# Two decoder blocks with gated linear attention, mLSTM, latent attention and feed-forward

A Trainium2 kernel in Tile, and a series of changes to it. Each change is traced through the code, then its result is given.

The kernel runs 1024 tokens through two blocks, with most large products done by `mm3` as three matmuls over high and low parts that `split` makes on ScalarE and VectorE. Matmuls write one-bank PSUM tiles (tags such as `big`, `y`, `tr`), and ScalarE or VectorE moves them to SBUF; larger intermediates go through DRAM scratch tensors on the `dma` queue. In the second block a software-pipelined loop runs `ml_out`, `ml_scores` and `ml_rows` on three successive token tiles, and after each part it advances the generator `units`, which fills in latent projections and gates. In `ml_scores` and `ml_out` of this version each PSUM tile takes 64-row matmuls from only one partition half. The framework derives semaphore waits from the reads and writes of tiles, and a tag's slot passes on when all accesses to its former tile are done.

## The inputs

The reference program's inputs, by name, type and shape:

~~~text
x: float32 [1, 1024, 1024]
norm_mix: float32 [1, 1024]
w_in: float32 [1, 1024, 5664]
w_decay_up_fwd: float32 [1, 16, 512]
b_decay_fwd: float32 [1, 512]
w_decay_up_bwd: float32 [1, 16, 512]
b_decay_bwd: float32 [1, 512]
gla_norm: float32 [1, 1024]
w_branch_gla: float32 [1, 1024, 1024]
w_pool_group: float32 [1, 4, 128, 256]
pool_scale: float32 [1, 1024]
w_out: float32 [1, 1024, 1024]
norm_ffn: float32 [1, 1024]
w_ffn_in: float32 [1, 1024, 5632]
w_ffn_out: float32 [1, 2816, 1024]
norm_final: float32 [1024]
positions_2: int32 [1, 1024]
norm_pre_mix_2: float32 [1, 1024]
w_in_2: float32 [1, 1024, 1960]
b_gates_2: float32 [1, 8]
conv_w_2: float32 [1, 4, 512]
conv_b_2: float32 [1, 512]
ml_head_norm_2: float32 [1, 512]
q_norm_2: float32 [1, 256]
w_uq_2: float32 [1, 256, 768]
kv_norm_2: float32 [1, 128]
w_ukv_2: float32 [1, 128, 1024]
w_out_2: float32 [1, 1024, 1024]
norm_post_mix_2: float32 [1, 1024]
norm_pre_mlp_2: float32 [1, 1024]
w_up_2: float32 [1, 1024, 4096]
w_down_2: float32 [1, 4096, 1024]
norm_post_mlp_2: float32 [1, 1024]
~~~

## The kernel

This version passes the check below. Parts that the changes do not touch are left out, as marked.

~~~python
from contextlib import ExitStack
import numpy as np
import concourse.bass as bass
import concourse.tile as tile
from concourse import mybir
from concourse._compat import with_exitstack
from concourse.masks import make_identity
F32 = mybir.dt.float32
F32R = mybir.dt.float32r
BF16 = mybir.dt.bfloat16
I32 = mybir.dt.int32
AF = mybir.ActivationFunctionType
ALU = mybir.AluOpType
AX = mybir.AxisListType
PSUM = bass.MemoryType.PSUM
DRAM = bass.MemoryType.DRAM
P = 128
S = 1024
D = 1024
NT = S // P
KD = D // P
HALF = 512
EPS = 1e-6
GH = 4
PANELS = (4, 3, 3, 8)
GLA_AHEAD = 800
OUT_AHEAD = 300
FW = 3
N_SR = sum(PANELS) - 16
FF = 2816
FF2 = 4096
@with_exitstack
def tile_blocks(ctx, tc, A, out):
    nc = tc.nc
    act, dve, pool, pe, dma = nc.scalar, nc.vector, nc.gpsimd, nc.tensor, nc.sync
    def open_pool(es, name, bufs=1, **kw):
        return es.enter_context(tc.tile_pool(name=name, bufs=bufs, reuse_waits="tile", **kw))
    uid = [0]
    def nm(base):
        uid[0] += 1
        return f"{base}{uid[0]}"
    def f(ap):
        return ap.bitcast(F32)
    const = ctx.enter_context(tc.tile_pool(name="const", bufs=1))
    up = ctx.enter_context(tc.tile_pool(name="up", bufs=1))
    psb = ctx.enter_context(tc.tile_pool(name="psb", bufs=4, space=PSUM))
    dram = ctx.enter_context(tc.tile_pool(name="dram", bufs=1, space=DRAM))
    W = {}
    wa = ctx.enter_context(tc.tile_pool(name="wa", bufs=1, reuse_waits="tile"))
    def open_w(nraw=0):
        es = ExitStack()
        W.update(b=open_pool(es, nm("wb")), nraw=nraw, es=es, turn=[])
    def w_either(shape, dtype, n):
        if not W["turn"]:
            W["turn"] = [0, 1, 1, 0]
        return (W["b"] if W["turn"].pop(0) else wa).tile(shape, dtype, tag="w", name=nm(n), bufs=3)
    def w_tile(shape, dtype, n):
        if not W["nraw"]:
            return w_either(shape, dtype, n)
        return wa.tile(shape, dtype, tag="w", name=nm(n), bufs=3)
    def raw_tile(shape, dtype, n):
        if not W["nraw"]:
            return w_either(shape, dtype, n)
        return W["b"].tile(shape, dtype, tag="raw", name=nm(n), bufs=W["nraw"])
    def psum_big(n):
        return psb.tile([P, 512], F32, tag="big", name=nm(n), bufs=4)
    ident = const.tile([P, P], F32, name="ident")
    make_identity(nc, ident)
    mhalf = const.tile([P, 8], F32, name="mhalf")
    pool.memset(mhalf, -0.5)
    def split(hl_hi, hl_lo, src):
        act.copy(out=hl_hi, in_=src)
        dve.tensor_sub(out=hl_lo, in0=src, in1=hl_hi)
    def load_w(segs, a, place=None):
# ... lines 75 to 83 left out
        return w
    def wview(w, k0, kn, c0, cn):
        return w[k0 * P:(k0 + kn) * P, c0:c0 + cn].rearrange("(k p) n -> p k n", p=P)
    def mm3(ps, pairs):
        n = len(pairs)
        for i, ((ah, al), (bh, bl)) in enumerate(pairs):
            pe.matmul(ps, ah, bh, start=(i == 0), stop=False)
            pe.matmul(ps, ah, bl, start=False, stop=False)
            pe.matmul(ps, al, bh, start=False, stop=(i == n - 1))
    def sbuf_u(n):
        return up.tile([P, 4, 2, HALF], F32R, tag="u", name=nm(n), bufs=6)
    def act_k(X, k, half, c0=0, cn=HALF):
        t = X[k // 4][half]
        return (t[:, k % 4, 0, c0:c0 + cn], t[:, k % 4, 1, c0:c0 + cn])
    def act_tok(X, k, t):
        return act_k(X, k, t // 4, (t % 4) * P, P)
    def panel(src, c0):
        return load_w([wview(src, 0, KD, c0, P)], KD)
    def fm_psum(w, X, half):
        ps = psum_big("psf")
        mm3(ps, [((w[:, 0, k], w[:, 1, k]), act_k(X, k, half)) for k in range(KD)])
        return ps
    def tok_weights(src, segs, a=4, place=None):
        return [load_w([wview(src, a * kg, a, c0, cn) for c0, cn in segs], a, place) for kg in range(KD // a)]
    def tok_psum(ps, X, t, ws):
        a = KD // len(ws)
        mm3(ps, [(act_tok(X, k, t), (ws[k // a][:, 0, k % a, :], ws[k // a][:, 1, k % a, :])) for k in range(KD)])
    def rstd_of(ss, n, width, out, tmp):
        dve.tensor_scalar(out=tmp, in0=ss, scalar1=1.0 / n, scalar2=EPS, op0=ALU.mult, op1=ALU.add)
        pool.tensor_tensor(out=out, in0=tmp, in1=mhalf[:, 0:width], op=ALU.pow)
    def norm_rows(tp, x, g, dst, junk):
        st = tp.tile([P, 4], F32, tag="st", name=nm("st"), bufs=4)
        act.activation(out=junk, in_=x, func=AF.Square, accum_out=st[:, 0:1])
        rstd_of(st[:, 0:1], D, 1, st[:, 2:3], st[:, 1:2])
        dve.scalar_tensor_tensor(out=dst, in0=x, scalar=st[:, 2:3], in1=g, op0=ALU.mult, op1=ALU.mult)
    def norm_add(tp, x, g, res, cuts=1, eng=pool):
        st = tp.tile([P, 4], F32, tag="st", name=nm("st"), bufs=4)
        xg = tp.tile([P, D], F32, tag="xn", name=nm("xg"), bufs=2)
        n = D // cuts
        cc = [slice(i * n, (i + 1) * n) for i in range(cuts)]
        for i, c in enumerate(cc):
            junk = tp.tile([P, D], BF16, tag="junk", name=nm("junk"), bufs=1)
# ... lines 126 to 133 left out
    def to_fm(pst, tag, xn, X, t):
        half, o = t // 4, (t % 4) * P
        for g in range(2):
            ps = pst.tile([P, 4, P], F32, tag=tag, name=nm("pt"))
            for j in range(4):
                k = 4 * g + j
                pe.transpose(ps[:, j, :], xn[:, k * P:(k + 1) * P], ident)
            d = X[g][half]
            split(d[:, :, 0, o:o + P], d[:, :, 1, o:o + P], ps)
    def bcast_row(tp_, src, n, tag, bufs=1):
        t = tp_.tile([P, n], F32, tag=tag, name=nm(tag), bufs=bufs)
        dma.dma_start(out=t, in_=src.partition_broadcast(P))
        return t
    x_tok = A["x"][0]
    w_in = A["w_in"][0]
    p_scr = dram.tile([2, GH, P, S], F32, name="p_scr")
    on_scr = dram.tile([D, S], F32, name="on_scr")
    ta_scr = dram.tile([D, S], F32, name="ta_scr")
    tb_scr = dram.tile([D, S], F32, name="tb_scr")
    sr_scr = dram.tile([D, S], F32, name="sr_scr")
    yb_scr = dram.tile([D, S], F32, name="yb_scr")
    rope_scr = dram.tile([P, S], F32, name="rope_scr")
    cn_scr = dram.tile([S, 448], F32, name="cn_scr")
    o_scr = dram.tile([S, 512], F32, name="o_scr")
    h_scr = dram.tile([S, 512], F32, name="h_scr")
    r_scr = dram.tile([4, 2, S], F32, name="r_scr")
    x1_scr = dram.tile([S, D], F32, name="x1_scr")
    f_scr = dram.tile([7, (FF // 256 - 2) * P, HALF], F32, name="f_scr")
    f2_scr = dram.tile([7, (FF2 // 256 - 2) * P, HALF], F32, name="f2_scr")
    fl_scr = dram.tile([512, S], F32, name="fl_scr")
    fl2_scr = dram.tile([512, S], F32, name="fl2_scr")
    x2_scr = dram.tile([S, D], F32, name="x2_scr")
    x3_scr = dram.tile([S, D], F32, name="x3_scr")
# ... lines 167 to 173 left out
    def load_x(t):
        xt = za.tile([P, D], F32, tag="xt", name=nm("xt"), bufs=4)
        dma.dma_start(out=xt, in_=x_tok[t * P:(t + 1) * P, :])
        return xt
    def v_weights(h):
        return tok_weights(w_in, [(1024 + 256 * h, 256)])
    v_un = {}
    def proj_v_tile(h, ws, t):
        if t == 0:
            v_un[h] = up.tile([P, NT, 2, 256], F32R, tag="u", name=nm("v"), bufs=6)
        ps = psum_big("psv")
        tok_psum(ps[:, 0:256], hT, t, ws)
        v = v_un[h][:, t]
        split(v[:, 0], v[:, 1], ps[:, 0:256])
# ... lines 188 to 192 left out
    bdec = const.tile([P, 2, GH], F32, name="bdec")
    wlr_raw = za.tile([P, KD, 32], F32, name="wlr_raw")
    wlr = za.tile([P, 2, KD, 3, 32], F32R, name="wlr")
    cmask = zb.tile([P, S + 64], F32, name="cmask")
    wraw = zb.tile([96, 2, HALF], F32, tag="a", name="wraw", bufs=1)
    wst = zb.tile([96, 2, HALF], F32R, name="wst")
    lrT = zb.tile([96, S], F32R, name="lrT")
# ... lines 200 to 212 left out
    for t in range(NT):
# ... lines 214 to 218 left out
        junk = za.tile([P, D], BF16, tag="junk", name=nm("junk"), bufs=1)
# ... lines 220 to 222 left out
        if t % 4 == 3:
            hf = t // 4
            c = slice(hf * HALF, (hf + 1) * HALF)
            ps = ps0.tile([P, 512], F32, tag="z", name=nm("pl"))
# ... lines 227 to 233 left out
    for h0 in range(0, GH, 2):
        items = [(h, d) for h in range(h0, h0 + 2) for d in (1, 0)]
        e4 = zb.tile([P, 4, S], F32, tag="e", name=nm("e"), bufs=1)
        a4 = zb.tile([P, 4, S], F32, tag="a", name=nm("a"), bufs=1)
        for i, (h, d) in enumerate(items):
            e, a = e4[:, i], a4[:, i]
            for hf in range(2):
                c = slice(hf * HALF, (hf + 1) * HALF)
                ps = ps0.tile([P, 512], F32, tag="z", name=nm("psz"))
# ... lines 243 to 256 left out
    def proj_qk(h):
        for d_, c0, tag, sc in ((q_t, 0, "q", float(P) ** -0.5), (k_t, 512, "k", 1.0)):
            w = panel(w_in, c0 + h * P)
            t = ga_.tile([P, S], F32, tag=tag, name=nm(tag), bufs=2)
            for hf in range(2):
                ps = fm_psum(w, hT, hf)
                act.activation(out=t[:, hf * HALF:(hf + 1) * HALF], in_=ps, func=AF.Copy, scale=sc)
                d_[h] = t
                yield
    def proj_head(h):
        yield from proj_qk(h)
        if h > 0:
            ws = v_weights(h)
            for t in range(NT):
                proj_v_tile(h, ws, t)
                yield
    def gate_panel(i):
# ... lines 274 to 276 left out
        for hf in range(2):
            ps = fm_psum(w, hT, hf)
            tt = ga_.tile([P, HALF], F32, tag="tg", name=nm("tg"), bufs=2)
# ... lines 280 to 282 left out
    def r_panel(j):
        w = panel(w_in, 2048 + j * P)
        for hf in range(2):
            ps = fm_psum(w, hT, hf)
            tt = ga_.tile([P, HALF], F32, tag="tg", name=nm("tr"), bufs=2)
            act.activation(out=tt, in_=ps, func=AF.Tanh, scale=0.5)
            dve.scalar_tensor_tensor(out=tt, in0=tt, scalar=1.0, in1=ps, op0=ALU.add, op1=ALU.mult)
            dma.dma_start(out=sr_scr[j * P:(j + 1) * P, hf * HALF:(hf + 1) * HALF], in_=tt)
            yield
# ... lines 292 to 297 left out
    def gla_prep(h, d, g):
        c = slice(g * 256, (g + 1) * 256)
        pv = gp.tile([P, 256], F32, tag="p", name=nm("p"), bufs=3)
# ... lines 301 to 303 left out
        e1 = gp.tile([P, 256], F32, tag="e1", name=nm("e1"), bufs=2)
        e2 = gp.tile([P, 256], F32, tag="e2", name=nm("e2"), bufs=2)
        e3 = gp.tile([P, 256], F32, tag="e3", name=nm("e3"), bufs=2)
# ... lines 307 to 316 left out
        qf = gp.tile([P, 2, 192], F32, tag="qf", name=nm("qf"), bufs=1)
        qhl = gp.tile([P, 2, 2, 192], F32R, tag="qhl", name=nm("qhl"), bufs=2)
# ... lines 319 to 327 left out
        kf = gp.tile([P, 256], F32, tag="kf", name=nm("kf"), bufs=1)
        khl = gp.tile([P, 2, 256], F32R, tag="khl", name=nm("khl"), bufs=2)
        pool.tensor_mul(out=kf, in0=k, in1=e2)
        split(khl[:, 0], khl[:, 1], kf)
        ks = gp.tile([P, 256], F32, tag="ks", name=nm("ks"), bufs=2)
        dve.tensor_mul(out=ks, in0=k, in1=e3)
        dve.tensor_mul(out=v3(ks)[:, :, first, :], in0=v3(ks)[:, :, first, :], in1=dec[:, :, second:second + 1].broadcast_to([P, 2, 64]))
        dt = gp.tile([P, 2], F32, tag="dt", name=nm("dt"), bufs=4)
        dve.tensor_mul(out=dt, in0=dec[:, :, 0], in1=dec[:, :, 1])
        ps = psm.tile([P, 512], F32, tag="tr", name=nm("pk"))
        for j in range(2):
            pe.transpose(ps[:, j * P:(j + 1) * P], ks[:, j * P:(j + 1) * P], ident)
        kt = gp.tile([P, 2, 256], F32R, tag="kt", name=nm("kt"), bufs=2)
        split(kt[:, 0], kt[:, 1], ps[:, 0:256])
        return qhl, khl, kt, dt
    def scores(ps, khl, qhl, j):
        o = slice(j * P, (j + 1) * P)
        mm3(ps[:, 0:192], [((khl[:, 0, o], khl[:, 1, o]), (qhl[:, 0, j], qhl[:, 1, j]))])
    def inter(qhl, j, st):
        return ((qhl[:, 0, j, 0:P], qhl[:, 1, j, 0:P]), (st[:, 0], st[:, 1]))
    selm = const.tile([P, P], F32, name="selm")
    pool.memset(selm, 1.0)
    pool.affine_select(out=selm, in_=selm, pattern=[[1, P]], compare_op=ALU.is_ge, fill=0.0, base=0, channel_multiplier=-1)
    selu = const.tile([P, P], mybir.dt.uint32, name="selu")
# ... lines 352 to 355 left out
    def gla_group(i):
# ... lines 357 to 362 left out
        for j in ((0, 1) if d == 0 else (1, 0)):
# ... lines 364 to 366 left out
            sc = psm.tile([P, 512], F32, tag="sc", name=nm("sc"))
            scores(sc, khl, qhl, j)
            if t != (NT - 1 if d == 0 else 0):
                pk = psm.tile([P, 512], F32, tag="kv", name=nm("kv"))
                mm3(pk[:, 0:256], [((kt[:, 0, j * P:(j + 1) * P], kt[:, 1, j * P:(j + 1) * P]), (v[:, 0], v[:, 1]))])
                Sn = gp.tile([P, 256], F32, tag="S", name=nm("S"), bufs=2)
# ... lines 373 to 376 left out
                Sh = gp.tile([P, 2, 256], F32R, tag="Sh", name=nm("Sh"), bufs=2)
                split(Sh[:, 0], Sh[:, 1], Sn)
                state[h, d] = (Sn, Sh)
            if d == 1:
                s_ = gp.tile([P, P], F32, tag="sb", name=nm("sb"), bufs=8)
# ... lines 382 to 384 left out
                if st is not None:
                    po = psm.tile([P, 512], F32, tag="o", name=nm("po"))
                    mm3(po[:, 0:256], [inter(qhl, j, st)])
                    o_ = gp.tile([P, 256], F32, tag="ob", name=nm("ob"), bufs=7)
                    act.copy(out=o_, in_=po[:, 0:256])
                    ob[h, t] = o_
            else:
# ... lines 392 to 395 left out
                sh = gp.tile([P, 2, P], F32R, tag="sh", name=nm("sh"), bufs=2)
                act.copy(out=sh[:, 0], in_=s_)
                pool.tensor_sub(out=sh[:, 1], in0=s_, in1=sh[:, 0])
                po = psm.tile([P, 512], F32, tag="o", name=nm("po"))
# ... lines 400 to 405 left out
    def gla_out(h, t, po, o_b):
        o_ = gp.tile([P, 256], F32, tag="on", name=nm("on"), bufs=2)
# ... lines 408 to 411 left out
        st = gp.tile([P, 4], F32, tag="gst", name=nm("gst"), bufs=4)
        jk = gp.tile([P, 256], BF16, tag="gj", name=nm("gj"), bufs=1)
# ... lines 414 to 416 left out
        ps = psm.tile([P, 512], F32, tag="tr", name=nm("pon"))
        for j in range(2):
            pe.transpose(ps[:, j * P:(j + 1) * P], o_[:, j * P:(j + 1) * P], ident)
        if t % 2 == 0:
            ostage[h] = gp.tile([P, 2, 256], F32, tag="os", name=nm("os"), bufs=2)
# ... lines 422 to 439 left out
    def psum_y(n):
        return ps2.tile([P, 512], F32, tag="y", name=nm(n), bufs=2)
# ... lines 442 to 444 left out
    gn = const.tile([P, 8], F32, name="gn")
    dma.dma_start(out=gn, in_=A["gla_norm"][0].rearrange("(k p) -> p k", p=P))
    dve.tensor_scalar(out=gn, in0=gn, scalar1=0.5, scalar2=None, op0=ALU.mult)
    psc = const.tile([P, 8], F32, name="psc")
    dma.dma_start(out=psc, in_=A["pool_scale"][0].rearrange("(k p) -> p k", p=P))
    edge = pp.tile([P, 4, 2, 8], F32, name="edge")
    dma.dma_start(out=edge, in_=A["pool_edge"].rearrange("g s e -> (g s e)").partition_broadcast(P))
    og = [[sbuf_u("og") for h in range(2)], [None, None]]
    wpr = pp.tile([P, 4, 256], F32, tag="pd", name="wpr", bufs=2)
    dma.dma_start(out=wpr, in_=A["w_pool_group"][0].rearrange("g k n -> k g n"))
    wpool = pp.tile([P, 2, 4, 256], F32R, name="wpool")
    split(wpool[:, 0], wpool[:, 1], wpr)
    def pool_group(g):
# ... lines 458 to 460 left out
        u = pp.tile([P, S + 16], F32, tag="pu", name=nm("pu"), bufs=1)
# ... lines 462 to 469 left out
        while step < win:
            n -= step
            dst = pp.tile([P, S + 16], F32, tag="pd", name=nm("pd"), bufs=2)
# ... lines 473 to 475 left out
        dve.tensor_mul(out=src[:, 0:8], in0=src[:, 0:8], in1=edge[:, g, 0, :])
        dve.tensor_mul(out=src[:, S - 8:S], in0=src[:, S - 8:S], in1=edge[:, g, 1, :])
        dve.scalar_tensor_tensor(out=src[:, 0:S], in0=src[:, 0:S], scalar=1.0 / win, in1=u[:, 8:8 + S], op0=ALU.mult, op1=ALU.subtract)
        pl = pp.tile([P, 2, S], F32R, tag="pl", name=nm("pl"), bufs=1)
        split(pl[:, 0], pl[:, 1], src[:, 0:S])
        return pl
    def pool_out(g, pl):
        for e in range(2):
            j = 2 * g + e
            tb = pp.tile([P, S], F32, tag="ptb", name=nm("ptb"), bufs=2)
            dma.dma_start(out=tb, in_=tb_scr[j * P:(j + 1) * P, :])
            pool.tensor_scalar(out=tb, in0=tb, scalar1=1.0, scalar2=psc[:, j:j + 1], op0=ALU.add, op1=ALU.mult)
            for hf in range(2):
                c = slice(hf * HALF, (hf + 1) * HALF)
                ps = psum_y("psp")
                mm3(ps, [((wpool[:, 0, g, e * P:(e + 1) * P], wpool[:, 1, g, e * P:(e + 1) * P]), (pl[:, 0, c], pl[:, 1, c]))])
                dve.tensor_mul(out=tb[:, c], in0=ps, in1=tb[:, c])
            dma.dma_start(out=yb_scr[j * P:(j + 1) * P, :], in_=tb)
    def gate_r(j):
        if j >= N_SR:
            w = panel(w_in, 2048 + j * P)
        on = tpp.tile([P, S], F32, tag="on", name=nm("on"), bufs=2)
        dma.dma_start(out=on, in_=on_scr[j * P:(j + 1) * P, :])
        for hf in range(2):
            c = slice(hf * HALF, (hf + 1) * HALF)
            tt = tpp.tile([P, HALF], F32, tag="tt", name=nm("tt"), bufs=3)
# ... lines 502 to 517 left out
    og[1] = [ogp.tile([P, 4, 2, HALF], F32R, tag="og", name=nm("og"), bufs=2) for h in range(2)]
# ... lines 519 to 521 left out
    for j in range(8):
        w = panel(A["w_branch_gla"][0], j * P)
        ta = tpp.tile([P, S], F32, tag="on", name=nm("ta"), bufs=2)
        dma.dma_start(out=ta, in_=ta_scr[j * P:(j + 1) * P, :])
        yb = ogp.tile([P, S], F32, tag="yb", name=nm("yb"), bufs=2)
# ... lines 527 to 544 left out
    for t in range(NT):
        xt = xps[t // 4].tile([P, D], F32, tag="x1", name=nm("x1"), bufs=4)
# ... lines 547 to 549 left out
    h2 = {}
    def out_proj(src, X, fn, last, ws=None):
        def quarter(qd, ws, t):
            ps = psum_big("pso")
            tok_psum(ps[:, 0:256], X, t, ws)
            fn(qd, t, ps[:, 0:256])
        for qd in range(2):
            ws = ws or tok_weights(src, [(qd * 256, 256)])
            for t in range(NT):
                quarter(qd, ws, t)
            ws = None
        wl = [tok_weights(src, [(qd * 256, 256)]) for qd in (2, 3)]
        stages = len(last)
        for t in range(NT + stages - 1):
# ... lines 564 to 569 left out
    def add_x1(qd, t, ps):
        c = slice(qd * 256, (qd + 1) * 256)
        dve.tensor_add(out=x1[t][:, c], in0=x1[t][:, c], in1=ps)
    def to_blocks(xn, B, t):
        if t == 0:
            B.update(B11=sbuf_u("b11"), B21=sbuf_u("b21"))
        if t == 4:
            B.update(B22=sbuf_u("b22"), T=up.tile([P, KD, HALF], F32, tag="u", name=nm("T"), bufs=6))
        o = (t % 4) * P
        c = slice(o, o + P)
        for g in range(2):
            ps = ps2.tile([P, 4, P], F32, tag="tr", name=nm("pt"))
            for j in range(4):
                k = 4 * g + j
                pe.transpose(ps[:, j, :], xn[:, k * P:(k + 1) * P], ident)
            if t < 4 or g == 1:
                d = B["B22" if t >= 4 else "B21" if g else "B11"]
                split(d[:, :, 0, c], d[:, :, 1, c], ps)
# ... lines 588 to 594 left out
    def norm_x1(t):
        dma.dma_start(out=x1_scr[t * P:(t + 1) * P, :], in_=x1[t])
        xns[t] = tpp.tile([P, D], F32, tag="xn", name=nm("xn"), bufs=2)
        norm_rows(tpp, x1[t], g_ffn, xns[t], xns[t])
    ropec = tpp.tile([P, 4], F32, name="ropec")
    dma.dma_start(out=ropec, in_=A["rope_c"])
    posi = tpp.tile([P, S], I32, tag="cy", name="posi", bufs=2)
    dma.dma_start(out=posi, in_=A["positions_2"].partition_broadcast(P))
    ang = tpp.tile([P, S], F32, tag="cy", name="ang", bufs=2)
    nn = tpp.tile([P, S], F32, tag="cy", name="nn", bufs=2)
# ... lines 605 to 607 left out
    MAGIC = 1.5 * 2.0 ** 23
    def cw(v, bits):
        m, e = np.frexp(v)
        return float(np.ldexp(np.floor(m * 2.0 ** bits), int(e) - bits))
# ... lines 612 to 629 left out
    PRE = 4
    UNITS = (("P1", "P2"), ("P5", "P6"), ("P3", "P7"), ("P4",))
    def wide_in(src, cols, B, consume, side):
# ... lines 633 to 635 left out
        fi4 = open_pool(es, nm("fi4"), side="right")
        raws, ts, X = {}, {}, {}
        def tmp(tag, bufs):
            return (fa if tag == "t" else fi).tile([P, HALF], F32, tag=tag, name=nm(tag), bufs=bufs)
        def load(i):
            W["turn"] = [i % 2]
            raws[i] = raw_tile([P, KD, 256], F32, "raw")
            (dma if i < PRE else act).dma_start(out=raws[i], in_=wview(src, 0, KD, cols[i], 256))
        def combos():
            b11, b21, b22, Tf = B["B11"], B["B21"], B["B22"], B["T"]
            T1, T2 = sbuf_u("T1"), sbuf_u("T2")
            for T, k in ((T1, 0), (T2, 4)):
                for j in range(4):
                    c = slice(j * P, (j + 1) * P)
                    split(T[:, :, 0, c], T[:, :, 1, c], Tf[:, k:k + 4, c])
            T3 = fi4.tile([P, 4, 2, HALF], F32R, name=nm("T3"))
            t4s = []
            for j in range(4):
                c = slice(j * P, (j + 1) * P)
                t3 = fi.tile([P, 4, P], F32, tag="c", name=nm("tf"), bufs=4)
                t4 = fi.tile([P, 4, P], F32, tag="g", name=nm("tf"), bufs=8)
                pool.tensor_sub(out=t3, in0=Tf[:, 4:8, c], in1=b11[:, :, 0, c])
                dve.tensor_sub(out=t3, in0=t3, in1=b11[:, :, 1, c])
                split(T3[:, :, 0, c], T3[:, :, 1, c], t3)
                pool.tensor_sub(out=t4, in0=b21[:, :, 0, c], in1=Tf[:, 4:8, c])
                dve.tensor_add(out=t4, in0=t4, in1=b21[:, :, 1, c])
                t4s.append(t4)
            T4 = sbuf_u("T4")
            for j in range(4):
                c = slice(j * P, (j + 1) * P)
                split(T4[:, :, 0, c], T4[:, :, 1, c], t4s[j])
            X.update(P1=b11, P2=b21, P3=b22, P4=T4, P5=T1, P6=T2, P7=T3)
        sums = {}
        def operands(i, u):
            raw = raws[i]
            a11, a12, a21, a22 = (raw[:, 4 * k:4 * k + 4, m * P:(m + 1) * P] for m, k in ((0, 0), (0, 1), (1, 0), (1, 1)))
            n = 4 * len(UNITS[u])
            if u in (1, 2):
                v = fi.tile([P, KD, P], F32, tag="s", name=nm("s"), bufs=2)
# ... lines 675 to 681 left out
            else:
                v = raw[:, :, 0:P] if u == 0 else a22
            W["turn"] = [(i + u + (u > 0 and i < PRE)) % 2]
            w = w_tile([P, 2, n, P], F32R, "wo")
            split(w[:, 0], w[:, 1], v)
            return w
        def product(i, p, w, e):
# ... lines 689 to 691 left out
            mm3(ps, prs)
            if p == "P1" or p == "P5":
                t = ts[p, i] = tmp("t", 7)
                act.copy(out=t, in_=ps)
# ... lines 696 to 720 left out
        X.update(P1=B["B11"], P2=B["B21"])
        seq = [(i, 0) for i in range(PRE)] + [(i, u) for i in range(len(cols)) for u in range(4) if u or i >= PRE]
        ops = {}
        LEAD = 2
        for n in range(len(seq) + LEAD):
            if n == PRE:
                combos()
            if n < len(seq):
                i, u = seq[n]
                if i not in raws:
                    load(i)
                if u == 2 and i + 1 < len(cols) and i + 1 not in raws:
                    load(i + 1)
                ops[i, u] = operands(i, u)
# ... lines 735 to 740 left out
    OUT_ORDER = ("P1", "P5", "P6", "P4", "P7", "P3", "P2")
# ... lines 742 to 746 left out
        def put(p, x):
            dma.dma_start(out=scr[OUT_ORDER.index(p), j * P:(j + 1) * P, :], in_=x)
# ... lines 749 to 781 left out
    def wide_out(src, scr, last_scr, n_tiles, groups, turns, init, tail):
        eo, el = ExitStack(), ExitStack()
        accb = open_pool(eo, nm("accb"), side="right")
        XB = accb.tile([P, 4, D], F32, name=nm("XB"))
        acc = open_pool(eo, nm("acc"), side="right")
        XA = acc.tile([P, 4, D], F32, name=nm("XA"))
        accl = open_pool(el, nm("accl"), side="right")
        a7 = accl.tile([P, 4, HALF], F32, name=nm("a7"))
# ... lines 790 to 794 left out
        def rows(j, n, e):
            t = raw_tile([P, n, D], F32, "or")
            dma.dma_start(out=t, in_=src[2 * j * P:2 * (j + n) * P, :].rearrange("(k e p) n -> e p k n", e=2, p=P)[e])
            return t
        G = {}
        def operand(gi, p, si):
            j, q = subs[gi][si]
            g = G.setdefault((gi, si), {})
            w = up.tile([P, 2, q, 2, HALF], F32R, tag="u", name=nm("op"), bufs=6)
            o = [(w[:, i, :, 0], w[:, i, :, 1]) for i in range(2)]
            def factor(j, n, place):
                t = place([P, n, HALF])
                dma.dma_start(out=t, in_=scr[OUT_ORDER.index(p), j * P:(j + n) * P, :].rearrange("(k p) n -> p k n", p=P))
                return t
# ... lines 809 to 814 left out
            else:
                a = factor(j, q, lambda s_: accl.tile(s_, F32, tag="ar", name=nm("ar"), bufs=4))
# ... lines 817 to 842 left out
        def product(gi, p, si, w):
            q = subs[gi][si][1]
            end = si == len(subs[gi]) - 1
            if si == 0:
                open_ps["now"] = [psum_big("pw") if banks[0] % 2 == 0 else psum_y("pw") if t % 2 else
                                  ps2.tile([P, 512], F32, tag="tr", name=nm("pw"), bufs=2) for t in range(4)]
# ... lines 849 to 866 left out
        F_ = {}
        def final(j):
            if j < 0:
                FH = [up.tile([P, 4, 2, HALF], F32R, tag="u", name=nm("fh"), bufs=6) for h in range(2)]
                F_.update(H=FH)
                for i in (0, 2):
                    for h in range(2):
                        r = accl.tile([P, 2, HALF], F32, tag="ar", name=nm("ar"), bufs=4)
# ... lines 875 to 886 left out
        LEAD = 4
        ops = {}
        for n in range(len(prep)):
# ... lines 890 to 897 left out
            if n == 0:
                a16 = up.tile([P, 2, 4, HALF], F32, tag="u", name=nm("a16"), bufs=6)
# ... lines 900 to 923 left out
        for t in range(NT):
            x = (XA, XB)[t // 4][:, t % 4]
            o = slice((t % 4) * P, (t % 4 + 1) * P)
            for e in range(2):
                c = slice(e * HALF, (e + 1) * HALF)
                ps = psum_y("py")
                FH = F_["H"][t // 4]
# ... lines 931 to 936 left out
    def ffn_tail():
# ... lines 938 to 941 left out
        def ffn_last(t, x1):
            if t % 4 == 0:
                for g in range(2):
                    aT[g][t // 4] = sbuf_u("aT")
            x2 = fp.tile([P, D], F32, tag="x2", name=nm("x2"), bufs=2)
            norm_rows(fp, x1, g_fin, x2, x2)
            dma.dma_start(out=x2_scr[t * P:(t + 1) * P, :], in_=x2)
            norm_rows(fp, x2, g_pre, x1, x1)
            to_fm(ps2, "tr", x1, aT, t)
# ... lines 951 to 959 left out
    bg = vpl.tile([P, 8], F32, name="bg")
    dma.dma_start(out=bg, in_=A["b_gates_2"].partition_broadcast(P))
    gts = vpl.tile([P, NT, 8], F32, name="gts")
    qn_b = bcast_row(c2, A["q_norm_2"], 256, "qnb")
    kvn_b = bcast_row(c2, A["kv_norm_2"], 128, "kvnb")
    def small_norm(src, n, g, dst):
        jk = c2.tile([P, 256], BF16, tag="sj", name=nm("sj"), bufs=1)
        st = c2.tile([P, 4], F32, tag="st", name=nm("st"), bufs=4)
        act.activation(out=jk[:, 0:n], in_=src, func=AF.Square, accum_out=st[:, 0:1])
        rstd_of(st[:, 0:1], n, 1, st[:, 2:3], st[:, 1:2])
        dve.scalar_tensor_tensor(out=dst, in0=src, scalar=st[:, 2:3], in1=g, op0=ALU.mult, op1=ALU.mult)
    def fn_gates(t, ps):
        ps = ps[:, 256:456]
        dve.tensor_add(out=gts[:, t, :], in0=ps[:, 0:8], in1=bg)
        cn = c2.tile([P, 192], F32, tag="cn", name=nm("cn"), bufs=2)
        small_norm(ps[:, 8:136], 128, kvn_b, cn[:, 0:128])
        act.copy(out=cn[:, 128:192], in_=ps[:, 136:200])
        dma.dma_start(out=cn_scr[t * P:(t + 1) * P, 256:448], in_=cn)
    va = []
    for t in range(NT):
        v_ = vpl.tile([P, 4, 130], F32, tag="va", name=nm("va"), bufs=8)
        pool.memset(v_[:, :, 128:130], 1.0)
        va.append(v_)
    def fn_v(e, t, ps):
        act.copy(out=va[t][:, 2 * e:2 * e + 2, 0:128], in_=ps[:, 0:256].rearrange("p (h d) -> p h d", h=2))
# ... lines 985 to 990 left out
    logf = vpl.tile([P, NT, 4], F32, name="logf")
    lg2 = vpl.tile([P, NT, 4], F32, name="lg2")
# ... lines 993 to 997 left out
    ro = vpl.tile([4, 2, P], F32, name="ro")
    pool.memset(ro[:, 0, :], 1.0)
    pool.memset(ro[:, 1, :], 0.0)
    m0 = vpl.tile([4, 1], F32, name="m0")
    pool.memset(m0, 0.0)
    cols = vpl.tile([P, NT, 20], F32, name="cols")
    mprev = m0
    for t in range(NT):
        pt = ps2.tile([P, 512], F32, tag="tr", name=nm("pg"))
        pe.transpose(pt[0:4, 0:P], gts[:, t, 0:4], ident)
        pe.transpose(pt[0:4, P:2 * P], logf[:, t, :], ident)
        b_ = cp.tile([4, P], F32, tag="rb", name=nm("rb"), bufs=2)
        rw = cp.tile([4, 5, P], F32, tag="rw", name=nm("rw"), bufs=3)
        M_ = rw[:, 4, :]
# ... lines 1012 to 1018 left out
        pc = ps2.tile([P, 512], F32, tag="tr", name=nm("pc"))
        for i in range(5):
            pe.transpose(pc[:, 4 * i:4 * i + 4], rw[:, i, :], ident[0:4, 0:4])
        dve.tensor_copy(out=cols[:, t, :], in_=pc[:, 0:20])
    act.activation(out=cols[:, :, 4:8], in_=cols[:, :, 4:8], func=AF.Exp, scale=-1.0)
    act.activation(out=cols[:, :, 12:16], in_=cols[:, :, 12:16], func=AF.Exp)
    cw_t = vpl.tile([P, 4, 4], F32, name="cw_t")
    cb_t = vpl.tile([P, 4], F32, name="cb_t")
# ... lines 1027 to 1029 left out
    mqk = up.tile([P, 2, 2, S], F32, tag="u", name="mqk", bufs=6)
    for j in range(4):
# ... lines 1032 to 1035 left out
        xpd = cp.tile([P, S + 4], F32, tag="cx", name=nm("cx"), bufs=2)
# ... lines 1037 to 1040 left out
        y_ = cp.tile([P, S], F32, tag="cy", name=nm("cy"), bufs=1)
# ... lines 1042 to 1063 left out
    def fill_weights(c0):
        return tok_weights(w_in2, [(c0, 256)], place=lambda *a: fwp.tile(*a, tag="fw", name=nm("fw"), bufs=FW))
    def fill_cq():
        ws = fill_weights(1544)
        for t in range(NT):
            ps = psum_big("pst")
            tok_psum(ps[:, 0:256], aT, t, ws)
            cn = c2.tile([P, 256], F32, tag="to", name=nm("cq"), bufs=2)
            small_norm(ps[:, 0:256], 256, qn_b, cn)
            dma.dma_start(out=cn_scr[t * P:(t + 1) * P, 0:256], in_=cn)
            yield
    def fill_gate(e):
        ws = fill_weights(1024 + 256 * e)
        for t in range(NT):
            ps = psum_big("pst")
            tok_psum(ps[:, 0:256], aT, t, ws)
            to = c2.tile([P, 256], F32, tag="to", name=nm("to"), bufs=2)
            act.activation(out=to, in_=ps[:, 0:256], func=AF.Tanh, scale=0.5)
            dma.dma_start(out=o_scr[t * P:(t + 1) * P, e * 256:(e + 1) * 256], in_=to)
            yield
    rt = ap0.tile([P, S], F32, name="rt")
    dma.dma_start(out=rt, in_=rope_scr)
    dup = ap0.tile([P, P], F32, name="dup")
    dma.dma_start(out=dup, in_=A["dup_c"])
    at_t = {}
    def att_latents():
        cqT = up.tile([P, 2, 2, S], F32R, tag="u", name="cqT", bufs=6)
# ... lines 1091 to 1099 left out
        for t in range(NT):
            c = slice(t * P, (t + 1) * P)
            if t % 2 == 0:
                cn2 = raw_tile([P, 2, 448], F32, "cnr")
                dma.dma_start(out=cn2, in_=cn_scr[t * P:(t + 2) * P, :].rearrange("(t p) n -> p t n", p=P))
                krp = ap0.tile([P, 256], F32, tag="krp", name=nm("krp"), bufs=1)
# ... lines 1106 to 1114 left out
            if t % 2 == 1:
                c = slice((t - 1) * P, (t + 1) * P)
                ps = psum_big("pkr")[:, 0:256]
                pe.matmul(ps, dup[64:128], krp[64:128], start=True, stop=True)
                act.copy(out=kT3[64:128, 0, c], in_=ps[64:128])
                dve.tensor_sub(out=kT3[64:128, 1, c], in0=ps[64:128], in1=kT3[64:128, 0, c])
            yield
    def att_values():
        ckT, kT3, wkv = (at_t[n] for n in ("ckT", "kT3", "wkv"))
        kT2 = up.tile([P, 2, 2, S], F32R, tag="u", name="kT2", bufs=6)
        Vt = [up.tile([P, 4, 2, HALF], F32R, tag="u", name=nm("Vt"), bufs=6) for _ in range(2)]
# ... lines 1126 to 1140 left out
    def all_units():
        yield from fill_cq()
        lat = att_latents()
        for _ in fill_gate(0):
            yield
            next(lat)
        yield from fill_gate(1)
        next(lat, None)
        yield from att_values()
    units = all_units()
    mixT = [[None, None], [None, None]]
    mq, mk = mqk[:, 0], mqk[:, 1]
    mbs, wbs, kws, Cs = {}, {}, {}, {-1: None}
    def ml_rows(t):
        c = slice(t * P, (t + 1) * P)
        mb = mbs[t] = mla.tile([P, 4, P], F32, tag="mb", name=nm("mb"), bufs=3)
        pm = psum_big("pmr")
        for h in range(4):
            pe.transpose(pm[:, h * P:(h + 1) * P], cols[:, t, 16 + h:17 + h].broadcast_to([P, P]), ident)
        pw_ = psum_big("pwr")
        for h in range(4):
            pe.matmul(pw_[64 * (h % 2):64 * (h % 2) + 64, h // 2 * P:(h // 2 + 1) * P], cols[:, t, 8 + h:9 + h].broadcast_to([P, 64]), ident, start=True, stop=True)
        if t < NT - 1:
            for p2 in range(2):
                pe.transpose(pw_[:, (2 + p2) * P:(3 + p2) * P], mk[:, p2, c], ident)
        for h in range(4):
            dve.tensor_scalar(out=mb[:, h, :], in0=pm[:, h * P:(h + 1) * P], scalar1=cols[:, t, h:h + 1], scalar2=0.0, op0=ALU.subtract, op1=ALU.max)
        act.activation(out=mb, in_=mb, func=AF.Exp, scale=-1.0)
        pool.tensor_mul(out=mb, in0=mb, in1=selm.unsqueeze(1).broadcast_to([P, 4, P]))
        wb = wbs[t] = mla.tile([P, 2, P], F32, tag="wb", name=nm("wb"), bufs=2)
        act.activation(out=wb, in_=pw_[:, 0:256].rearrange("p (a s) -> p a s", a=2), func=AF.Exp)
        if t < NT - 1:
            kw = kws[t] = mla.tile([P, 4, 64], F32, tag="kw", name=nm("mkw"), bufs=2)
            dve.tensor_tensor(out=kw, in0=pw_[:, 256:512].rearrange("p (h d) -> p h d", h=4), in1=cols[:, t, 12:16].unsqueeze(2).broadcast_to([P, 4, 64]), op=ALU.mult)
    def ml_scores(t):
        c = slice(t * P, (t + 1) * P)
        mb, wb, C_ = mbs[t], wbs.pop(t), Cs[t - 1]
        mb4 = mb.rearrange("p (a b) s -> p a b s", b=2)
        for b2 in range(2):
            sc = psum_y("msc")
            r = slice(64 * b2, 64 * b2 + 64)
            for j in range(2):
                pe.matmul(sc[:, j * P:(j + 1) * P], mk[r, j, c], mq[r, j, c], start=True, stop=True)
            dve.tensor_mul(out=mb4[:, :, b2, :], in0=sc[:, 0:256].rearrange("p (h s) -> p h s", h=2), in1=mb4[:, :, b2, :])
        if C_ is not None:
            qw = qws[t] = mlp_.tile([P, 2, P], F32, tag="qw", name=nm("mqw"), bufs=2)
            pool.tensor_mul(out=qw, in0=mq[:, :, c], in1=wb)
        if t < NT - 1:
            kw = kws.pop(t)
            Cn = Cs[t] = mla.tile([P, 2, 130], F32, tag="C", name=nm("mC"), bufs=3)
            for p2 in range(2):
                kv = psum_y("mkv")
                h0 = 2 * p2
                pe.matmul(kv[:, 0:260], kw[:, h0:h0 + 2].rearrange("p a b -> p (a b)"), va[t][:, h0:h0 + 2].rearrange("p a b -> p (a b)"), start=True, stop=True)
                for h2_ in range(2):
                    r = slice(64 * h2_, 64 * h2_ + 64)
                    if C_ is None:
                        act.copy(out=Cn[r, p2], in_=kv[r, h2_ * 130:h2_ * 130 + 130])
                    else:
                        dve.scalar_tensor_tensor(out=Cn[r, p2], in0=C_[r, p2], scalar=wb[r, p2, P - 1:P], in1=kv[r, h2_ * 130:h2_ * 130 + 130], op0=ALU.mult, op1=ALU.add)
    qws = {}
    def ml_out(t):
        mb, C_, qw = mbs.pop(t), Cs.pop(t - 1), qws.pop(t, None)
        nums = mlp_.tile([P, 4, 130], F32, tag="nu", name=nm("nu"), bufs=2)
        n4 = nums.rearrange("p (a b) e -> p a b e", b=2)
        for h2_ in range(2):
            nu = ps2.tile([P, 512], F32, tag="tr", name=nm("mnu"), bufs=2)
            r = slice(64 * h2_, 64 * h2_ + 64)
            for p2 in range(2):
                h = 2 * p2 + h2_
                o = nu[:, p2 * 130:p2 * 130 + 130]
                pe.matmul(o, mb[:, h, :], va[t][:, h], start=True, stop=C_ is None)
                if C_ is not None:
                    pe.matmul(o, qw[r, p2], C_[r, p2], start=False, stop=True)
            act.copy(out=n4[:, :, h2_], in_=nu[:, 0:260].rearrange("p (h e) -> p h e", h=2))
        st = mlp_.tile([P, 16], F32, tag="mst", name=nm("mst"), bufs=2)
        jk = mlp_.tile([P, P], BF16, tag="mj", name=nm("mj"), bufs=1)
        act.activation(out=st[:, 0:4], in_=nums[:, :, 128], func=AF.Abs)
        for h in range(4):
            act.activation(out=jk, in_=nums[:, h, 0:128], func=AF.Square, accum_out=st[:, 4 + h:5 + h])
        dve.tensor_max(st[:, 0:4], st[:, 0:4], cols[:, t, 4:8])
        dve.reciprocal(out=st[:, 0:4], in_=st[:, 0:4])
        dve.tensor_mul(out=st[:, 8:12], in0=st[:, 0:4], in1=st[:, 0:4])
        dve.tensor_mul(out=st[:, 8:12], in0=st[:, 8:12], in1=st[:, 4:8])
        rstd_of(st[:, 8:12], 128, 4, st[:, 12:16], st[:, 4:8])
        dve.tensor_mul(out=st[:, 8:12], in0=st[:, 12:16], in1=st[:, 0:4])
        hn = mlp_.tile([P, 512], F32, tag="hn", name=nm("hn"), bufs=1)
        for h in range(4):
            dve.scalar_tensor_tensor(out=hn[:, h * P:(h + 1) * P], in0=nums[:, h, 0:128],
                                     scalar=st[:, 8 + h:9 + h], in1=hnb[:, h * P:(h + 1) * P], op0=ALU.mult, op1=ALU.mult)
        dma.dma_start(out=h_scr[t * P:(t + 1) * P, :], in_=hn)
    for s_ in range(NT + 2):
        for part, t in ((ml_out, s_ - 2), (ml_scores, s_ - 1), (ml_rows, s_)):
            if 0 <= t < NT:
                part(t)
            next(units, None)
    for _ in units:
        pass
    ml.close()
# ... lines 1240 to 1242 left out
    maskb = ap_.tile([P, P], BF16, name="maskb")
    idb = ap_.tile([P, P], BF16, name="idb")
# ... lines 1245 to 1248 left out
    def V(t, h):
        return Vt[t // 4].rearrange("p t l n -> p t (l n)")[:, t % 4, h * P:(h + 1) * P]
# ... lines 1251 to 1254 left out
    def att_q(h):
        wr = ap_.tile([P, 2, P], F32, tag="wr", name=nm("wr"), bufs=1)
        for o, c0, cn_ in ((0, 0, 96), (96, 80, 16), (112, 64, 16)):
            dma.dma_start(out=wr[:, :, o:o + cn_], in_=wq3[:, :, h * 96 + c0:h * 96 + c0 + cn_])
        wq = ap_.tile([P, 2, 2, P], F32R, tag="wq", name=nm("wq"), bufs=2)
        act.activation(out=wq[:, 0], in_=wr, func=AF.Copy, scale=asc)
        dve.scalar_tensor_tensor(out=wq[:, 1], in0=wr, scalar=asc, in1=f(wq[:, 0]), op0=ALU.mult, op1=ALU.subtract)
        qT = ap_.tile([P, 2, S], F32R, tag="qT", name=nm("qT"), bufs=2)
        for hf in range(2):
            c = slice(hf * HALF, (hf + 1) * HALF)
            ps = psum_y("pq")
            mm3(ps, [((wq[:, 0, k], wq[:, 1, k]), (cqT[:, k, 0, c], cqT[:, k, 1, c])) for k in range(2)])
            qf = ap_.tile([P, HALF], F32, tag="qf", name=nm("aqf"), bufs=2)
# ... lines 1268 to 1271 left out
    def att_rows(qT, kT, t, sums, pr):
        n = (t + 1) * P
        c = slice(t * P, (t + 1) * P)
        st = ap_.tile([P, 2], F32, tag="ast", name=nm("ast"), bufs=4)
        pcs = []
        for i, k0 in enumerate(range(0, n, HALF)):
            kn = min(HALF, n - k0)
            ps = psum_big("psc")
            diag = k0 + kn == n
            pe.matmul(ps[:, 0:kn], qT[:, 0, c], kT[:, 0, k0:k0 + kn], start=True, stop=False)
            pe.matmul(ps[:, 0:kn], qT[:, 0, c], kT[:, 1, k0:k0 + kn], start=False, stop=False)
            pe.matmul(ps[:, 0:kn], qT[:, 1, c], kT[:, 0, k0:k0 + kn], start=False, stop=not diag)
            if diag:
                pe.matmul(ps[:, kn - P:kn], idb, maskb, start=False, stop=True)
            dve.tensor_reduce(out=st[:, i:i + 1], in_=ps[:, 0:kn], axis=AX.X, op=ALU.max, negate=True)
            pcs.append((ps, k0, kn))
        if len(pcs) > 1:
# ... lines 1289 to 1292 left out
    def att_keys(hp):
        for hf in range(2):
            c = slice(hf * HALF, (hf + 1) * HALF)
            ps = psum_y("pkn")
            mm3(ps, [((wkv[:, 0, 0, 2 * hp:2 * hp + 2].rearrange("p h d -> p (h d)"), wkv[:, 1, 0, 2 * hp:2 * hp + 2].rearrange("p h d -> p (h d)")), (ckT[:, 0, c], ckT[:, 1, c]))])
            for i in range(2):
                pi = ps[64 * i:64 * i + 64]
                kT = kTs[(2 * hp + i) % 3]
                act.copy(out=kT[0:64, 0, c], in_=pi)
                dve.tensor_sub(out=kT[0:64, 1, c], in0=pi, in1=kT[0:64, 0, c])
    qTs, sums_, hvs, prs_, PTs = {}, {}, {}, {}, {}
    def att_head(h):
        if h == 0:
            qTs[h] = att_q(h)
        if h % 2 == 0:
            att_keys(h // 2)
            sums_[h // 2] = apb.tile([P, 2, NT, 2], F32, tag="sums", name=nm("sums"), bufs=2)
            pool.memset(sums_[h // 2], 0.0)
        if h:
            qTs[h] = att_q(h)
    def att_a(h, t):
        pr = ap_.tile([P, S], F32, tag="pr", name=nm("pr"), bufs=4)
        att_rows(qTs[h], kTs[h % 3], t, sums_[h // 2][:, h % 2], pr)
        prs_[h, t] = pr
    def att_b(h, t):
        b = t // 2
        if t % 2 == 0:
            PTs[h, b] = [apb.tile([P, 4, 2, 256], F32R, tag="PT", name=nm("PT"), bufs=3) for _ in range(1 + b // 2)]
        PT, pr = PTs[h, b], prs_.pop((h, t))
        o = (t % 2) * P
        for g in range((t + 4) // 4):
            m = min(4, t + 1 - 4 * g)
            pt = ps2.tile([P, 4, P], F32, tag="tr", name=nm("ppt"))
# ... lines 1326 to 1329 left out
    def att_c(h, b):
        PT = PTs.pop((h, b))
# ... lines 1332 to 1334 left out
        hv = hvs[hp]
        po = psum_y("ppv")
        nk = 2 * b + 2
        for j in range(nk):
# ... lines 1339 to 1346 left out
    def att_recip(hp, t0, tn):
        rs = apb.tile([P, 2, tn], F32, tag="rs", name=nm("rs"), bufs=2)
# ... lines 1349 to 1351 left out
        pt = ps2.tile([P, 4, P], F32, tag="tr", name=nm("prs"))
        pe.transpose(pt[0:2 * tn, 0, :], rs.rearrange("p e t -> p (e t)"), ident)
        rr = apb.tile([2 * tn, P], F32, tag="rr", name=nm("rr"), bufs=2)
        act.copy(out=rr, in_=pt[0:2 * tn, 0, :])
        c = slice(t0 * P, (t0 + tn) * P)
        if t0 == 0:
            Rs[hp] = apb.tile([P, S], F32, tag="R", name=nm("R"), bufs=1)
# ... lines 1359 to 1362 left out
    def att_norm(hp, hf):
        hv, R = hvs[hp], Rs[hp]
        c = slice(hf * HALF, (hf + 1) * HALF)
        pool.tensor_mul(out=hv[:, c], in0=hv[:, c], in1=R[:, c])
        d_ = mixT[1][hf]
        act.copy(out=d_[:, hp, 0], in_=hv[:, c])
        pool.tensor_sub(out=d_[:, hp, 1], in0=hv[:, c], in1=d_[:, hp, 0])
    hms = {}
    def load_h(i):
        hms[i] = w_tile([P, 2, 2, 512], F32, "hm")
        for j, scr in enumerate((h_scr, o_scr)):
            dma.dma_start(out=hms[i][:, :, j], in_=scr[i * 256:(i + 1) * 256, :].rearrange("(t p) n -> p t n", p=P))
    def mix_h(t):
# ... lines 1376 to 1379 left out
        pool.tensor_add(out=hm[:, 0], in0=hm[:, 0], in1=hm[:, 1])
        pt = psum_y("pmt").rearrange("p (a b) -> p a b", a=4)
        for h in range(4):
            pe.transpose(pt[:, h, :], hm[:, 0, h * P:(h + 1) * P], ident)
# ... lines 1384 to 1386 left out
    DB, DC = 2, 5
# ... lines 1388 to 1425 left out
    y = [yps[t // 4].tile([P, D], F32, tag="y", name=nm("y"), bufs=4) for t in range(NT)]
# ... lines 1427 to 1429 left out
    def put_mix(qd, t, ps):
        act.copy(out=y[t][:, qd * 256:(qd + 1) * 256], in_=ps)
    x3s = {}
    def norm_mix(t):
        x2 = tpp.tile([P, D], F32, tag="xr", name=nm("xr"), bufs=3)
        dma.dma_start(out=x2, in_=x2_scr[t * P:(t + 1) * P, :])
        for _ in norm_add(tpp, y[t], g_pm, x2):
            pass
        dma.dma_start(out=x3_scr[t * P:(t + 1) * P, :], in_=x2)
        x3s[t] = x2
    def norm_mlp(t):
        norm_rows(tpp, x3s.pop(t), g_pl, y[t], y[t])
# ... lines 1442 to 1444 left out
    def mlp_in(i, m, hf, c, tmp):
        h_ = tmp("g", 8)
        act.activation(out=h_, in_=c, func=AF.Relu)
        dve.tensor_mul(out=h_, in0=h_, in1=h_)
        spill_hidden(f2_scr, fl2_scr, FF2 // 256, i, m, hf, h_, blocks_.setdefault(i, {}), tmp)
    wide_in(A["w_up_2"][0], [256 * i for i in range(FF2 // 256)], mT, mlp_in, "right")
    def mlp_tail():
# ... lines 1452 to 1454 left out
        def mlp_last(t, y):
            x3 = fp.tile([P, D], F32, tag="x3", name=nm("x3"), bufs=2)
            dma.dma_start(out=x3, in_=x3_scr[t * P:(t + 1) * P, :])
            end = t == NT - 1
            for c in norm_add(fp, y, g_po, x3, 2 if end else 1, dve if end else pool):
                dma.dma_start(out=out[0, t * P:(t + 1) * P, c], in_=x3[:, c])
# ... lines 1461 to 1465 left out
_INS = [
# ... lines 1467 to 1492 left out
def kernel(**inputs):
# ... lines 1494 to 1499 left out
    for name, a in given.items():
        a = np.ascontiguousarray(a)
        arrays[f"in_{name}_dram"] = a
        args[name] = nc.dram_tensor(f"in_{name}_dram", a.shape, mybir.dt.from_np(a.dtype), kind="ExternalInput").ap()
    out = nc.dram_tensor("out_0_dram", (1, S, D), F32, kind="ExternalOutput").ap()
# ... lines 1505 to 1509 left out
~~~

## The check

Each version is built for the chip and then run in the instruction-level simulator with its race detector on. The run must end, and the outputs must be finite and agree with the reference within bounds. A version can fail by a data race (a PSUM bank conflict among them), a semaphore race, a deadlock, NaN or inf, wrong values, a read of memory that it has not written, or a refusal by the build. The simulator fills memory that was never written with NaN and refuses most reads of bytes that still belong to an earlier tile. Tile gives a tile its slot at its first write; tiles of one tag take their slots in the order in which the code first writes them, while other ready work may be reordered; a deadlock over slots is found when the kernel is built.

## Change 1, to the kernel above

~~~diff
--- before.py
+++ after.py
@@ -1212,7 +1212,7 @@
                 pe.matmul(o, mb[:, h, :], va[t][:, h], start=True, stop=C_ is None)
                 if C_ is not None:
                     pe.matmul(o, qw[r, p2], C_[r, p2], start=False, stop=True)
-            act.copy(out=n4[:, :, h2_], in_=nu[:, 0:260].rearrange("p (h e) -> p h e", h=2))
+            act.copy(out=nums[:, 2 * p2:2 * p2 + 2], in_=nu[:, 0:260].rearrange("p (h e) -> p h e", h=2))
         st = mlp_.tile([P, 16], F32, tag="mst", name=nm("mst"), bufs=2)
         jk = mlp_.tile([P, P], BF16, tag="mj", name=nm("mj"), bufs=1)
         act.activation(out=st[:, 0:4], in_=nums[:, :, 128], func=AF.Abs)
~~~

In `ml_out`, the copy out of `nu` now writes `nums[:, 2 * p2:2 * p2 + 2]` instead of `n4[:, :, h2_]`, with the loops above it unchanged. Two things are to be checked: whether the two copies together write all four heads of `nums` before the `AF.Abs` activation reads it, and whether each head's columns of `nu` arrive at that head's index in `nums`.

The copy stands after the inner `for p2 in range(2):` has ended, once per trip of `for h2_ in range(2):`. Python leaves `p2` at 1 there, so `nums[:, 2 * p2:2 * p2 + 2]` is `nums[:, 2:4]` on both trips. Indices 0 and 1 make up 2 x 130 x 4 = 1040 of the tile's 2080 bytes per partition, and no line of `ml_out` writes them. The next reader, `act.activation(out=st[:, 0:4], in_=nums[:, :, 128], func=AF.Abs)`, takes column 128 of all four indices. Already at t = 0 it reads bytes that still belong to whatever used that memory before `nums`.

Head order is broken too. Trip `h2_` = 0 puts heads 0 and 2 in columns 0:130 and 130:260 of `nu`, and trip 1 puts heads 1 and 3 there. Both pairs go to indices 2 and 3, the second over the first. Those wrong values would show only when outputs are compared, and the read of the unwritten indices is refused before that.

Verdict: it reads memory that it has not written, or goes out of bounds.

Result: the version read memory that it had not written, or went out of bounds.

~~~text
RuntimeError: Attempt to read data for sbuf tensor nu2408_14537 (id: 1678) accessed memory that's potentially conflicting with
  - gb2183_12786 (line 144, id: 1528)
~~~

## Change 2, to the kernel above

~~~diff
--- before.py
+++ after.py
@@ -640,7 +640,7 @@
         def load(i):
             W["turn"] = [i % 2]
             raws[i] = raw_tile([P, KD, 256], F32, "raw")
-            (dma if i < PRE else act).dma_start(out=raws[i], in_=wview(src, 0, KD, cols[i], 256))
+            dma.dma_start(out=raws[i], in_=wview(src, 0, KD, cols[i], 256))
         def combos():
             b11, b21, b22, Tf = B["B11"], B["B21"], B["B22"], B["T"]
             T1, T2 = sbuf_u("T1"), sbuf_u("T2")
@@ -1233,7 +1233,8 @@
         for part, t in ((ml_out, s_ - 2), (ml_scores, s_ - 1), (ml_rows, s_)):
             if 0 <= t < NT:
                 part(t)
-            next(units, None)
+            if s_ or part is ml_rows:
+                next(units, None)
     for _ in units:
         pass
     ml.close()
~~~

All loads in `load` of `wide_in` are now issued from `dma`, and the first step of the `ml_rows` loop advances `units` once instead of three times. Two things are to be checked: whether a load waiting on `dma` for its `raws[i]` slot never holds back a transfer which that slot's release needs, and whether every unit still runs before its results are read.

`load` still fills one raw tile per `i`, at the same point of the code and with the same `W["turn"]`; only the queue differs for `i >= PRE`. The Trainium skill, "DMA: Bandwidth & Descriptors", puts a DMA's wait on the issuing sequencer, so a waiting load does hold later transfers on `dma`, such as the spills of `put`. The load takes its slot from released ones, and a release depends on every access to the former tile. Those accesses are the splits and sums of `operands` for earlier columns, or matmuls on earlier `wo` tiles. The load is placed on its queue after these accesses have been scheduled, so they and the spills they rely on stand ahead of it, and nothing behind it is needed.

The loop advanced `units` 10 x 3 = 30 times; step `s_` = 0 now gives one, so 28. `for _ in units:` runs the rest before `ml.close()`. Inside `all_units` the order is unchanged: `fill_cq` writes `cn_scr` before `lat` starts, and `att_values` comes last. `ml_rows`, `ml_scores` and `ml_out` read none of these results, and readers such as `load_h` stand after the drain.

Verdict: it passes the check.

Result: the version passed the check.

## Change 3, to the kernel above

~~~diff
--- before.py
+++ after.py
@@ -1175,13 +1175,11 @@
     def ml_scores(t):
         c = slice(t * P, (t + 1) * P)
         mb, wb, C_ = mbs[t], wbs.pop(t), Cs[t - 1]
-        mb4 = mb.rearrange("p (a b) s -> p a b s", b=2)
-        for b2 in range(2):
-            sc = psum_y("msc")
-            r = slice(64 * b2, 64 * b2 + 64)
-            for j in range(2):
-                pe.matmul(sc[:, j * P:(j + 1) * P], mk[r, j, c], mq[r, j, c], start=True, stop=True)
-            dve.tensor_mul(out=mb4[:, :, b2, :], in0=sc[:, 0:256].rearrange("p (h s) -> p h s", h=2), in1=mb4[:, :, b2, :])
+        sc = psum_y("msc")
+        for h in range(4):
+            r = slice(64 * (h % 2), 64 * (h % 2) + 64)
+            pe.matmul(sc[:, h * P:(h + 1) * P], mk[r, h // 2, c], mq[r, h // 2, c], start=True, stop=True)
+        dve.tensor_mul(out=mb, in0=sc.rearrange("p (h s) -> p h s", h=4), in1=mb)
         if C_ is not None:
             qw = qws[t] = mlp_.tile([P, 2, P], F32, tag="qw", name=nm("mqw"), bufs=2)
             pool.tensor_mul(out=qw, in0=mq[:, :, c], in1=wb)
@@ -1202,17 +1200,16 @@
     def ml_out(t):
         mb, C_, qw = mbs.pop(t), Cs.pop(t - 1), qws.pop(t, None)
         nums = mlp_.tile([P, 4, 130], F32, tag="nu", name=nm("nu"), bufs=2)
-        n4 = nums.rearrange("p (a b) e -> p a b e", b=2)
-        for h2_ in range(2):
+        for p2 in range(2):
             nu = ps2.tile([P, 512], F32, tag="tr", name=nm("mnu"), bufs=2)
-            r = slice(64 * h2_, 64 * h2_ + 64)
-            for p2 in range(2):
+            for h2_ in range(2):
+                r = slice(64 * h2_, 64 * h2_ + 64)
                 h = 2 * p2 + h2_
-                o = nu[:, p2 * 130:p2 * 130 + 130]
+                o = nu[:, h2_ * 130:h2_ * 130 + 130]
                 pe.matmul(o, mb[:, h, :], va[t][:, h], start=True, stop=C_ is None)
                 if C_ is not None:
                     pe.matmul(o, qw[r, p2], C_[r, p2], start=False, stop=True)
-            act.copy(out=n4[:, :, h2_], in_=nu[:, 0:260].rearrange("p (h e) -> p h e", h=2))
+            act.copy(out=nums[:, 2 * p2:2 * p2 + 2], in_=nu[:, 0:260].rearrange("p (h e) -> p h e", h=2))
         st = mlp_.tile([P, 16], F32, tag="mst", name=nm("mst"), bufs=2)
         jk = mlp_.tile([P, P], BF16, tag="mj", name=nm("mj"), bufs=1)
         act.activation(out=st[:, 0:4], in_=nums[:, :, 128], func=AF.Abs)
~~~

`ml_scores` now puts four heads' scores in one `sc` and multiplies them into `mb` at once, and `ml_out` fills each `nu` with heads of one `p2`. Two things are to be checked: whether score matmuls reading partitions 0:64 and 64:128 never write the bank of `sc` at the same time, and whether the copies from `nu` fill `nums` in head order.

`sc` is [P, 512] in F32, 2048 bytes per partition, which is one PSUM bank. For h = 0 the matmul reads `mk[r, h // 2, c]` and `mq[r, h // 2, c]` on partitions 0:64; for h = 1 it reads partitions 64:128. Both write 128 columns of this bank on all 128 output partitions. They are adjacent on PE with no wait between them, and the only `dve.tensor_mul` comes after all four. The Trainium skill, "PSUM — Partial Sum Buffer", says that different row tiles may not write one bank and quadrant together, that software must synchronise them, and that disjoint columns still collide. Heads 0 and 1 are such a pair, unordered, already at t = 0.

In `ml_out`, column `h2_ * 130` of `nu` holds head `2 * p2 + h2_`, and the copies inside the `p2` loop write indices 0:2 and 2:4, so `nums` is complete and in order. Its `qw` matmuls now mix both halves in one `nu` as well, but `Cs[-1]` is None, so they start at t = 1, at step 3; the scores of t = 0 race at step 1.

Verdict: it fails with a data race.

Result: the version failed with a data race.

~~~text
PsumBankConflict: PSUM bank conflict (core 0): PE WRITE(msc2390_14431) and the earlier PE WRITE(msc2390_14431) both use PSUM bank 4, partitions 0-31, and nothing orders them: the earlier instruction is PE instruction #8239 and engine PE is only synchronized with PE instructions through #8184. PSUM collision: two Tensor Engine matmuls from different row tiles (stationary operands at SBUF partitions 0 and 64, tiling mode 64x128) write the same PSUM bank quadrant (partitions 0-127 and 0-127) without ordering. The PE array runs different row tiles of one tiling mode concurrently; on trn2 this is NRT error 1004 (PSUM_COLLISION) at 4 or more fp32 columns per matmul and silently wrong sums at 1-2 columns. Order the two with a semaphore wait, or put them on different banks. (neuron-cc's scheduler fences such pairs, in a pass concourse does not run; Tile serializes the accesses to each PSUM bank.)
[cut]
~~~

## Change 4, to the kernel above

~~~diff
--- before.py
+++ after.py
@@ -1202,17 +1202,16 @@
     def ml_out(t):
         mb, C_, qw = mbs.pop(t), Cs.pop(t - 1), qws.pop(t, None)
         nums = mlp_.tile([P, 4, 130], F32, tag="nu", name=nm("nu"), bufs=2)
-        n4 = nums.rearrange("p (a b) e -> p a b e", b=2)
-        for h2_ in range(2):
+        for p2 in range(2):
             nu = ps2.tile([P, 512], F32, tag="tr", name=nm("mnu"), bufs=2)
-            r = slice(64 * h2_, 64 * h2_ + 64)
-            for p2 in range(2):
+            for h2_ in range(2):
+                r = slice(64 * h2_, 64 * h2_ + 64)
                 h = 2 * p2 + h2_
-                o = nu[:, p2 * 130:p2 * 130 + 130]
+                o = nu[:, h2_ * 130:h2_ * 130 + 130]
                 pe.matmul(o, mb[:, h, :], va[t][:, h], start=True, stop=C_ is None)
                 if C_ is not None:
                     pe.matmul(o, qw[r, p2], C_[r, p2], start=False, stop=True)
-            act.copy(out=n4[:, :, h2_], in_=nu[:, 0:260].rearrange("p (h e) -> p h e", h=2))
+            act.copy(out=nums[:, 2 * p2:2 * p2 + 2], in_=nu[:, 0:260].rearrange("p (h e) -> p h e", h=2))
         st = mlp_.tile([P, 16], F32, tag="mst", name=nm("mst"), bufs=2)
         jk = mlp_.tile([P, P], BF16, tag="mj", name=nm("mj"), bufs=1)
         act.activation(out=st[:, 0:4], in_=nums[:, :, 128], func=AF.Abs)
~~~

In `ml_out`, the loops over `p2` and `h2_` are exchanged, so each `nu` holds two adjacent heads and is copied to `nums[:, 2 * p2:2 * p2 + 2]`. Two things are to be checked: whether the `qw` matmuls on different partition halves never write the bank of one `nu` at the same time, and whether the two copies fill all four heads of `nums` in order.

For one `p2`, PE receives four matmuls into one `nu` once `C_` exists: `mb[:, h, :]` for the even head, `qw[r, p2]` with `r` = 0:64, `mb[:, h, :]` for the odd head, and `qw[r, p2]` with `r` = 64:128. `nu` is 512 F32 columns, a single bank. The two `qw` matmuls write columns 0:130 and 130:260 of it, both on all 128 output partitions. Their operands start at partitions 0 and 64, so they are two row tiles of the array. The Trainium skill, "PSUM — Partial Sum Buffer", leaves it to software to synchronise different row tiles that write one bank, and disjoint columns do not help. The odd head's `mb` matmul stands between them, but it is another PE instruction and no wait; the `act.copy` follows all four. `Cs[-1]` is None, so the unordered pair first appears at t = 1.

The copies are in order: `p2` = 0 writes indices 0:2 from heads 0 and 1, and `p2` = 1 writes 2:4 from heads 2 and 3. All of `nums` is written, so the bank is the only fault.

Verdict: it fails with a data race.

Result: the version failed with a data race.

~~~text
PsumBankConflict: PSUM bank conflict (core 0): PE WRITE(mnu2440_14713) and the earlier PE WRITE(mnu2440_14713) both use PSUM bank 6, partitions 0-31, and nothing orders them: the earlier instruction is PE instruction #8396 and engine PE is only synchronized with PE instructions through #8348. PSUM collision: two Tensor Engine matmuls from different row tiles (stationary operands at SBUF partitions 0 and 64, tiling mode 64x128) write the same PSUM bank quadrant (partitions 0-127 and 0-127) without ordering. The PE array runs different row tiles of one tiling mode concurrently; on trn2 this is NRT error 1004 (PSUM_COLLISION) at 4 or more fp32 columns per matmul and silently wrong sums at 1-2 columns. Order the two with a semaphore wait, or put them on different banks. (neuron-cc's scheduler fences such pairs, in a pass concourse does not run; Tile serializes the accesses to each PSUM bank.)
[cut]
~~~
